# A change to a kernel

A Trainium2 kernel in raw Bass. Each change is traced through the code before it is run; then its result is given, and at the end why.

## The inputs

From the reference program:

~~~python
D_MODEL = 1024
BATCH = 1
SEQ = 256
DEPTH = 1
MEM_LEN = 256
EPS = 1e-6
M_HEADS = 4
M_DV = D_MODEL // 8
M_DQK = M_DV // 2
M_CONV = 4
M_CHUNK = 64
A_HEADS = 8
A_KV_HEADS = 2
A_DH = 64
WINDOW = 128
A_BLOCK = 128
X_HEADS = 4
X_DH = D_MODEL // X_HEADS
P_HEADS = 8
P_NKEYS = 128
P_EXPERTS = P_NKEYS * P_NKEYS
P_KEY_DIM = 128
P_TOPK = 16
P_TOKEN_BLOCK = 128
IN_SIZES = (M_HEADS * M_DQK, M_HEADS * M_DQK, M_HEADS * M_DV, M_HEADS * M_DV, M_HEADS, M_HEADS,
            A_HEADS * A_DH, A_KV_HEADS * A_DH, A_KV_HEADS * A_DH)
P_IN = sum(IN_SIZES)
MIX_WIDTH = M_HEADS * M_DV + A_HEADS * A_DH
DEPTH_2 = 2
SB_HEADS = 8
SB_HEAD_DIM = 64
SB_WIDTH = SB_HEADS * SB_HEAD_DIM
RET_HEADS = 4
RET_HEAD_DIM = 128
RET_WIDTH = RET_HEADS * RET_HEAD_DIM
EVEN_IN = 3 * SB_WIDTH + 4 * RET_WIDTH
GLA_HEADS = 4
GLA_DK = 128
GLA_DV = 256
GLA_K_WIDTH = GLA_HEADS * GLA_DK
GLA_V_WIDTH = GLA_HEADS * GLA_DV
GLA_GATE_RANK = 16
GLA_GATE_TAU = 16.0
D_FF = 2816
CONV_WIDTH = 3
def setup_inputs(seed=0):
    out = dict(first_inputs(seed))
    for name, value in second_inputs(seed + 1).items():
        if name != "x":
            out[name + "_2"] = value
    return out
def setup_inputs(seed=0):
    import zlib
    import numpy as np
    out = dict(_drawn_inputs(seed))
    spreads = {}
    factors = {'conv_b': 3.36,
     'b_igate': 64.0,
     'g_mhead': 4.32,
     'sinks': 2.995,
     'g_cross': 8.0,
     'g_mem': 8.0,
     'g_ffn': 31.894,
     'sb_q_gain_2': 8.0,
     'sb_k_gain_2': 8.0,
     'ret_out_gain_2': 4.913,
     'gla_b_alpha_2': 3.21,
     'gla_out_gain_2': 20.23,
     'ffn_conv_b_2': 8.0,
     'ffn_norm_g_2': 3.973}
    for name, (base, spread) in spreads.items():
        noise = np.random.default_rng([zlib.crc32(name.encode()), seed]).standard_normal(out[name].shape)
        drawn = base * np.exp(spread * noise) if base else spread * noise
        out[name] = __import__('jax').numpy.asarray(drawn.astype(out[name].dtype))
    for name, factor in factors.items():
        out[name] = (out[name] * factor).astype(out[name].dtype)
    return out
~~~

## The kernel

This version passes the check below. Parts that the changes do not touch are left out, as marked.

~~~python
from contextlib import ExitStack
import numpy as np
import concourse.bass as bass
from concourse import mybir
F32 = mybir.dt.float32
F32R = mybir.dt.float32r
U32 = mybir.dt.uint32
I32 = mybir.dt.int32
ALU = mybir.AluOpType
ACT = mybir.ActivationFunctionType
AX = mybir.AxisListType.X
P = 128
D = 1024
T = 256
TB = T // P
KD = D // P
EPS = 1e-6
RAW = 3
HIGH = 3
LOW = 2
SLOT = KD * 256
HALF = 64
NEG = -3.0e38
# ... lines 24 to 26 left out
UNIT = KD * P
RAW_U = 4
HIGH_U = 3
LOW_U = 2
GROUP = 4
SPLIT_FROM = P // GROUP
HOTS = 6
# ... lines 34 to 38 left out
SLOT_OF = {}
for _name, _n in WEIGHTS:
    SLOT_OF[_name] = sum(n for _, n in WEIGHTS[:[w for w, _ in WEIGHTS].index(_name)])
# ... lines 42 to 69 left out
def residual_turns(stage, n, first, begun=0):
    return [(stage, 2 - begun), (f"norm{n}", 1), (stage, 1), (f"norm{n}", 1), (stage, 1), (f"norm{n}", 1), (first, 1), (f"norm{n}", 1)]
SPREAD_AT = (20, 41)
def groups_of(q):
    def done(p):
        first, second = SPREAD_AT
# ... lines 76 to 79 left out
HALVED = [groups_of(q)[0] for q in range(SPREAD_AT[1] + 1, PAIRS) if groups_of(q)]
ORDER_OF = {g: i for i, g in enumerate(HALVED)}
def turns_of(g):
    first = g + sum(x < g for x in HALVED)
# ... lines 84 to 145 left out
def program(nc, t):
    with ExitStack() as ctx:
# ... lines 148 to 177 left out
        xmh = mixed("xmh", KD, T, dt=F32R)
# ... lines 179 to 185 left out
        whi = keep("whi", HIGH, SLOT, dt=F32R)
# ... lines 187 to 281 left out
        hi_u = units("hi_u", HIGH_U, UNIT, dt=F32R)
# ... lines 283 to 301 left out
        def pair_halves(q):
            return (chi0[:, :, :], clo0[:, :, :]) if q == 0 else (chi[:, q % 2, :, :], clo[:, q % 2, :, :])
# ... lines 304 to 368 left out
        normed = {0: (xh, xl), 1: (memh, meml), 2: (nh1, nl1), 3: (nh1, nl1), 4: halves_of[0], 5: halves_of[1], 6: halves_of[2], 7: halves_of[3]}
# ... lines 370 to 377 left out
        S = sem
# ... lines 379 to 468 left out
        def _(pe):
            cur = {}
            def open_(stage, i):
                bank, b, u = turn(stage, i)
                if u:
                    pe.wait_ge(bank_drained[b], u)
                cur["b"] = b
                return bank
            def close(ins):
                ins.then_inc(bank_full[cur["b"]], 1)
            def drained(stage, *which):
                for i in which:
                    _, b, u = turn(stage, i)
                    pe.wait_ge(bank_drained[b], u + 1)
            def slot(name, i, width=256, k=KD):
                n = SLOT_OF[name] + i
                pe.wait_ge(S("weights_split"), n + 1)
                return [w.rearrange("p (k n) -> p k n", k=k) for w in (whi[:, n % HIGH, :], wlo[:, n % LOW, :])]
            def freeing(ins):
                if cur.pop("free", False):
                    ins.then_inc(weights_used, 1)
                return ins
            def norm_T(n, src, i):
                bank = open_(f"norm{n}", i)
                for c in range(2):
                    for tb in range(TB):
                        a = (2 * i + c) * P
                        mm = pe.transpose(bank[:, c * T + tb * P:c * T + (tb + 1) * P], src[:, tb, a:a + P], ident)
                close(mm)
# ... lines 498 to 503 left out
            def three(out, lhs, rhs, first, last, skip=False):
                freeing(pe.matmul(out, lhs[0], rhs[0], start=first, stop=False, skip_group_check=skip))
                pe.matmul(out, lhs[0], rhs[1], start=False, stop=False, skip_group_check=skip)
                return pe.matmul(out, lhs[1], rhs[0], start=False, stop=last, skip_group_check=skip)
            def rows_of(n, i, bank, outs, w, src):
                drained(f"norm{n}", i)
                for out, lhs, rhs in outs:
                    for k in (2 * i, 2 * i + 1):
                        mm = three(out, lhs(w, src, k), rhs(w, src, k), k == 0 and out is outs[0][0], k == KD - 1, True)
                return mm
            def outs_T(bank):
                return [(bank[:, c * T:(c + 1) * T], lambda w, src, k, c=c: [p[:, k, c * P:(c + 1) * P] for p in w],
                         lambda w, src, k: [x[:, k, :] for x in src]) for c in range(2)]
            def outs_N(bank):
                return [(bank[:, tb * T:(tb + 1) * T], lambda w, src, k, tb=tb: [x[:, k, tb * P:(tb + 1) * P] for x in src],
                         lambda w, src, k: [p[:, k, :] for p in w]) for tb in range(TB)]
            def product_T(out, w, c0, src):
# ... lines 521 to 533 stand in the diff
            def chunk_T(stage, i, name, j, src):
                w = slot(name, j)
                bank = open_(stage, i)
                for c in range(2):
# ... lines 538 to 548 stand in the diff
            xm = (xmh, xml)
            pe.wait_ge(S("ident_loaded"), 16)
            for _ in range(6):
                pe.transpose(ps[7][:, 0:P], ident, ident)
            banks, of = [], []
            for i in range(4):
                banks.append(open_("norm0", i))
                of.append(cur["b"])
            for tb in range(TB):
                pe.wait_ge(S(f"x_loaded{tb}"), 16)
                for k in range(KD):
                    i, c = k // 2, k % 2
                    mm = pe.transpose(banks[i][:, c * T + tb * P:c * T + (tb + 1) * P], h[:, tb, k * P:(k + 1) * P], ident)
                    if tb and c:
                        cur["b"] = of[i]
                        close(mm)
            bank = open_("w_qk", 0)
            for i in range(4):
                if i < 3:
                    pe.wait_ge(S("first_low"), i + 1)
                    w = [x.rearrange("p (k n) -> p k n", k=KD) for x in (whi[:, 0, :], wlo[:, 0, :])]
                else:
                    w = slot("in", 0)
                mm = rows_of(0, i, bank, outs_T(bank), w, xn)
            close(mm)
            free_slot()
            bank = open_("w_qk", 1)
            for half in range(2):
                if half == 0:
                    pe.wait_ge(S("second_low"), 1)
                    w = [x.rearrange("p (k n) -> p k n", k=KD) for x in (whi[:, 1, :], wlo[:, 1, :])]
                else:
                    w = slot("in", 1)
                for c in range(2):
                    for k in range(4 * half, 4 * half + 4):
                        mm = three(bank[:, c * T:(c + 1) * T], [p[:, k, c * P:(c + 1) * P] for p in w], [x[:, k, :] for x in xn],
                                   k == 0 and c == 0, k == KD - 1, True)
            close(mm)
            free_slot()
            w = slot("in", 2)
            bank = open_("w_gk", 0)
            of = cur["b"]
# ... lines 591 to 593 left out
            cur["b"] = of
# ... lines 595 to 653 left out
            chunk("w_o", 1, "in", 9, xn)
            spread_roots(1)
            mem = normed[1]
# ... lines 657 to 693 left out
            for tb in range(TB):
                bank = open_("hmT", tb)
                for c in range(4):
                    mm = pe.transpose(bank[:, c * P:(c + 1) * P], hm[:, tb, c * P:(c + 1) * P], ident)
                close(mm)
# ... lines 699 to 710 stand in the diff
                if between:
                    between()
                    drained(stage, 3)
                    norm_T(n, h, 3)
                w = slot(*slot_of)
                bank = open_(first, 0)
                of = cur["b"]
                rows_of(n, 0, bank, outs(bank), w, normed[n])
                if not between:
                    drained(stage, 3)
                    norm_T(n, h, 3)
                for i in range(1, 4):
                    mm = rows_of(n, i, bank, outs(bank), w, normed[n])
                cur["b"] = of
                close(mm)
                free_slot()
            residual("res0", "out", 2, "xq", ("xq", 0), outs_T, between=lambda: chunk("xv", 1, "xv_b", 0, mem))
            for i in range(1, 4):
                chunk_T("xq", i, "xq", i, normed[2])
# ... lines 730 to 740 left out
            for i in range(2):
                chunk("xv", 2 + i, "xv_c", i, mem)
# ... lines 743 to 761 left out
            def key_products(tb, part):
                pe.wait_ge(S("keys_loaded"), 16)
                drained("pq", *range(4 * part, 4 * part + 4))
# ... lines 765 to 779 left out
            def unit(u):
                pe.wait_ge(S("unit_split"), u + 1)
                return hi_u[:, u % HIGH_U, :], low_unit(u)
            def unit_done(ins, u):
                if 0 < u < UNITS - 1:
                    ins.then_inc(S("unit_used"), 1)
                else:
                    freeing(ins)
# ... lines 788 to 824 left out
            for q in range(PAIRS):
                if q in SPREAD_AT:
# ... lines 827 to 829 left out
                    for i, src in enumerate((ef[:, tb, 0, :, :], ef[:, tb, 1, :, :], gate[:, tb, :])):
                        src = src if i == 2 else src.rearrange("p h k -> p (h k)")
                        mm = pe.transpose(bank[:, i * P:(i + 1) * P], src, ident)
                    close(mm)
                bank = open_("A", q)
                of = cur["b"]
# ... lines 836 to 842 left out
                cur["b"] = of
# ... lines 844 to 846 left out
            banks, of = [], []
            for i in range(4):
                banks.append(open_("peer", i))
                of.append(cur["b"])
            def up_half(c, w, half, tb):
                q, j = c // 2, c % 2
                tok = slice(tb * P, (tb + 1) * P)
                c_hi, c_lo = [x[:, j, tok] for x in pair_halves(q)]
                out, cs = banks[2 * half + tb][:, :], slice(half * 512, (half + 1) * 512)
                first = pe.matmul(out, c_hi, w[0][:, cs], start=(c == 0), stop=False)
                pe.matmul(out, c_hi, w[1][:, cs], start=False, stop=False)
                mm = pe.matmul(out, c_lo, w[0][:, cs], start=False, stop=(c == P - 1))
                if c == P - 1:
                    cur["b"] = of[2 * half + tb]
                    close(mm)
                return first
            for c in range(P - 2):
                if c % 2 == 0:
                    pe.wait_ge(S("coef_low"), c // 2 + 1)
                w = unit(P + c)
                for tb in range(TB):
                    for half in range(2):
                        mm = up_half(c, w, half, tb)
                        if tb + half == 0:
# ... lines 871 to 895 stand in the diff
                for tb in range(TB):
                    for q in range(2):
                        pe.wait_ge(S("sb_normed"), 2 * tb + q + 1)
# ... lines 899 to 946 left out
            def stick_values(g):
                drained("even", 12 + g)
                pe.wait_ge(S("sb_weights"), g + 1)
                bank = open_("sbout", g)
# ... lines 951 to 958 left out
            for i in range(14):
                if i:
                    chunk("even", i, "even", i, normed[4])
                if i == 5:
                    head_norms()
                elif i == 6:
                    stick_scores(0)
                elif i == 9:
# ... lines 967 to 969 left out
                elif i == 10:
                    retention_scores()
                elif i == 11:
                    retention_values()
                elif i == 12:
# ... lines 975 to 977 left out
            for tb in range(TB):
                bank = open_("rT", tb)
                for c in range(4):
                    mm = pe.transpose(bank[:, c * P:(c + 1) * P], sq4[:, tb, c * P:(c + 1) * P], ident)
# ... lines 982 to 988 stand in the diff
                    if i == 1:
                        spread_roots(5 + 2 * layer)
                banks, of = [], []
                for i in range(4):
                    banks.append(open_(res, i))
                    of.append(cur["b"])
                for i in range(11):
                    w = slot(f"down{layer}", i, D, 2)
                    pe.wait_ge(S("ffn_gated"), 22 * layer + 2 * i + 2)
                    for half in range(2):
                        for tb in range(TB):
                            if i == 10 and layer == 0 and half + tb == 2:
                                drained(res, 0, 1)
                                for q in range(2):
                                    norm_T(6, h, q)
                            for k in range(2):
                                kk = 2 * i + k
                                mm = three(banks[2 * half + tb][:, :], [x[:, kk, tb * P:(tb + 1) * P] for x in gated_of[layer]],
                                           [p[:, k, half * 512:(half + 1) * 512] for p in w], kk == 0, kk == 21)
                            if i == 10:
                                cur["b"] = of[2 * half + tb]
                                close(mm)
                    free_slot()
            ffn(0, "res3")
            w = slot("odd", 0)
            bank = open_("odd", 0)
            of = cur["b"]
            rows_of(6, 0, bank, outs_N(bank), w, normed[6])
            drained("res3", 2, 3)
            for i in range(2, 4):
                norm_T(6, h, i)
            rows_of(6, 1, bank, outs_N(bank), w, normed[6])
            w_ga = slot("odd", 1)
            ga = open_("ga", 0)
            of_ga = cur["b"]
            for i in range(2):
                rows_of(6, i, ga, outs_T(ga)[:1], w_ga, normed[6])
            for i in range(2, 4):
                mm = rows_of(6, i, bank, outs_N(bank), w, normed[6])
            cur["b"] = of
            close(mm)
            free_slot()
            for i in range(2, 4):
                mm = rows_of(6, i, ga, outs_T(ga)[:1], w_ga, normed[6])
            cur["b"] = of_ga
            close(mm)
            free_slot()
            def odd(i, between=None):
                w = slot("odd", 1 + i)
                bank = open_("odd", i)
                of = cur["b"]
# ... lines 1040 to 1055 left out
            pe.wait_ge(S("weights_hi"), n + 1)
            w_hi, w_lo = [w.rearrange("p (k n) -> p k n", k=KD) for w in (whi[:, n % HIGH, :], wlo[:, n % LOW, :])]
            bank = open_("odd", 1)
            of = cur["b"]
# ... lines 1060 to 1090 left out
            odd(5, between=scaled_heads)
            drained("glaT", 0, 1, 2, 3)
            pe.wait_ge(S("gla_scaled"), 6)
            for hd in range(4):
# ... lines 1095 to 1108 left out
                for tb in range(TB):
                    drained("gscore", 2 * hd + tb)
                    bank = open_("gout", 2 * hd + tb)
                    pe.matmul(bank[:, 0:T], aP[:, hd % 2, tb, :], v[tb], start=True, stop=False, skip_group_check=True)
                    for c in range(2):
                        ch = 2 * tb + c
                        o = HALF * c
                        if ch:
                            pe.wait_ge(S("state_ready"), 3 * hd + ch)
                            mm = pe.matmul(bank[o:o + HALF, 0:T], qgT[:, hd, ch * HALF:(ch + 1) * HALF],
                                           state[:, hd % 2, ch - 1, :], start=False, stop=True, skip_group_check=True)
# ... lines 1120 to 1126 left out
                        mm = pe.transpose(bank[:, c * P:(c + 1) * P], og[:, tb, k * P:(k + 1) * P], ident)
                    close(mm)
            def first_of_res4():
# ... lines 1130 to 1150 stand in the diff
            ffn(1, "res5")
        @block.scalar
        def _(act):
# ... lines 1154 to 1163 left out
            def drained(stage, *which):
                for i in which:
                    _, b, u = turn(stage, i)
                    act.wait_ge(bank_drained[b], u + 1)
# ... lines 1168 to 1175 left out
            def split_hi(n):
                act.wait_ge(loaded[n % RAW], 16 * (n // RAW + 1))
                if n >= HIGH:
                    act.wait_ge(weights_used, n - HIGH + 1)
                a(A(whi[:, n % HIGH, :], raw[:, n % RAW, :], ACT.Copy), S("weights_hi"))
            def point(m):
                if m + 2 < N_SLOTS and not BEFORE <= m + 2 < BEFORE + 2:
                    split_hi(m + 2)
            def norm_hi(n, i):
                bank = full(f"norm{n}", i)
# ... lines 1186 to 1192 stand in the diff
                for tb in range(TB):
                    ins = A(dst(tb), bank[:, tb * n:(tb + 1) * n], func, scale=r[:, tb:tb + 1])
                    if tb == 0:
                        a(ins)
                drain(ins, stage, i)
            def mix_hi(stage, i, c, tok):
                bank = full(stage, i)
                a(A(xmh[:, c:c + (2 if tok is None else 4), slice(0, T) if tok is None else slice(tok * P, (tok + 1) * P)],
                    bank[:, :].rearrange("p (c t) -> p c t", c=2 if tok is None else 4), ACT.Copy), S("high_made"))
# ... lines 1202 to 1206 left out
            for i, place in enumerate(QUARTERS):
                act.wait_ge(S("first_loaded") if i < 2 else loaded[0], 16)
                a(A(whi[:, 0, place], raw[:, 0, place], ACT.Copy), S("weights_hi") if i == 3 else S("first_high"))
# ... lines 1210 to 1212 left out
            for half in range(2):
                place = slice(half * SLOT // 2, (half + 1) * SLOT // 2)
                a(A(whi[:, 1, place], raw[:, 1, place], ACT.Copy), S("weights_hi") if half else S("second_high"))
# ... lines 1216 to 1257 left out
            for g in range(2):
                bank = full("mrow", g)
                for c in range(2):
                    hd = 2 * g + c
                    a(A(mE[:, hd, 0:T], bank[:, c * T:(c + 1) * T], ACT.Relu, bias=mcol[:, hd:hd + 1]))
                    last = A(mE[:, hd, T:T + P], bank[:, c * T + P:(c + 1) * T], ACT.Relu, bias=mcol[:, 4 + hd:5 + hd])
                    if c == 0:
                        a(last)
                drain(last, "mrow", g)
# ... lines 1267 to 1310 left out
            for tb in range(TB):
                mix_hi("hmT", tb, 0, tb)
# ... lines 1313 to 1318 left out
            def points(name, n=4):
                for i in range(n):
                    point(SLOT_OF[name] + i)
            def residual(stage, name, n, between=None):
                def squares_of(i):
                    drained(stage, i)
                    for tb in range(TB):
                        squares(h, tb, i, 4)
                for i in range(4):
                    point(SLOT_OF[name] + i)
                    if i:
                        squares_of(i - 1)
                        norm_hi(n, i - 1)
                if between:
                    squares_of(3)
                    between()
                    roots(n)
# ... lines 1336 to 1341 stand in the diff
            for i in range(4):
                point(SLOT_OF["xq"] + i)
                bank = full("xq", i)
# ... lines 1345 to 1356 left out
            for i in range(2):
                point(SLOT_OF["xv_c"] + i)
# ... lines 1359 to 1364 left out
            residual("res1", "xo", 3)
# ... lines 1366 to 1371 left out
            def unit_hi(u):
                act.wait_ge(S(f"unit_loaded{u % RAW_U}"), 16 * (u // RAW_U + 1))
                if u >= HIGH_U:
# ... lines 1375 to 1381 stand in the diff
                        unit_hi(u)
                bank = full("pq", i)
                drain(A(pqT[:, 2 * i:2 * i + 2, :], bank[:, :].rearrange("p (c t) -> p c t", c=2), ACT.Copy), "pq", i)
# ... lines 1385 to 1410 left out
            def coef_high(q):
# ... lines 1412 to 1414 left out
                a(A(by_block(pair_halves(q)[0]), spread_g[:, :, 2 * q:2 * q + 2, :], ACT.Copy), S("coef_high"))
# ... lines 1416 to 1529 left out
            mix_hi("sbout", 0, 0, None)
            for tb in range(TB):
                mix_hi("rT", tb, 4, tb)
# ... lines 1533 to 1539 stand in the diff
                    act.wait_ge(S("u_sum"), 22 * layer + m + 1)
                    if m >= 2:
                        drained(up, m - 2)
                    a(A(fs[:, s, :], fc[:, s, :], ACT.Silu), S("u_silu"))
                    if m:
                        drained(up, m - 1)
                        a(A(gated_of[layer][0][:, m - 1, :], gated[:, (m - 1) % 2, :], ACT.Copy), S("gated_high"))
                drained(up, 21)
                a(A(gated_of[layer][0][:, 21, :], gated[:, 1, :], ACT.Copy), S("gated_high"))
                for i in range(1, 11):
                    point(SLOT_OF[f"down{layer}"] + i)
            residual("res2", "even_out", 5)
# ... lines 1552 to 1559 left out
            point(SLOT_OF["odd"])
# ... lines 1561 to 1564 left out
            def odd_hi(i):
                split_hi(SLOT_OF["odd"] + 1 + i)
# ... lines 1567 to 1619 left out
            residual("res4", "odd_out", 7)
            ffn(1)
        @block.vector
        def _(dve):
            v = Steps(dve, S("vector_done"))
# ... lines 1625 to 1633 left out
            def drained(stage, *which):
                for i in which:
                    _, b, u = turn(stage, i)
                    dve.wait_ge(bank_drained[b], u + 1)
            def signal(name):
                dve.nop().then_inc(S(name), 1)
            def mean_squares(n):
                dve.wait_ge(S("squares"), TB * sum(PIECES[:n + 1]))
                ss = small[:, 0:8].rearrange("p (b i) -> p b i", b=TB)[:, :, 0:PIECES[n]]
                v(V.tensor_reduce(small[:, 8:10], ss, AX, ALU.add))
                v(V.tensor_scalar(small[:, 8:10], small[:, 8:10], 1.0 / D, EPS, ALU.mult, ALU.add), S("means"))
            def inv_root(n, means=True):
                if n > 1 and means:
                    mean_squares(n)
                dve.wait_ge(S("roots"), n + 1)
                r = root if n in BEHIND else mem_root
                v(V.reciprocal(r, small[:, 10:12]))
                if n == 4:
                    v(V.tensor_tensor(root, root, small[:, 20:22], ALU.mult))
                if n == 0:
                    v(V.tensor_scalar(window_root, root, HALF ** -0.5, None, ALU.mult))
                if n == 2:
                    v(V.tensor_scalar(cross_root, root, T ** -0.5, None, ALU.mult))
                signal("rooted" if n in BEHIND else "mem_rooted")
                if n in SPREADS:
                    for tb in range(TB):
                        v(V.tensor_scalar(diag[:, tb, :], ident, r[:, tb:tb + 1], None, ALU.mult), S("diag_made"))
# ... lines 1661 to 1670 stand in the diff
                        v(ins)
                drain(ins, f"norm{n}", i)
            def by_spread(dst, bank, stage, i, r=spread):
                drain(V.tensor_tensor(dst, bank[:, :].rearrange("p (c t) -> p c t", c=2),
                                      r[:, :].unsqueeze(1).to_broadcast([P, 2, T]), ALU.mult), stage, i)
            def split_lo(n, half=None):
                if half != 1:
                    dve.wait_ge(S("weights_hi"), n + 1)
                    if n >= LOW:
                        dve.wait_ge(weights_used, n - LOW + 1)
                place = slice(0, SLOT) if half is None else slice(half * SLOT // 2, (half + 1) * SLOT // 2)
                v(V.tensor_tensor(wlo[:, n % LOW, place], raw[:, n % RAW, place], whi[:, n % HIGH, place].bitcast(F32), ALU.subtract),
                  S("weights_split") if half != 0 else None)
            def point(m):
                if m + 1 < N_SLOTS and m + 1 != BEFORE:
                    split_lo(m + 1)
            def points(name, n=4):
                for i in range(n):
                    point(SLOT_OF[name] + i)
            order = [("wout", 0), ("wout", 1), ("hmT", 0), ("hmT", 1), ("xout", 0), ("xout", 1), ("xout", 2), ("xout", 3),
                     ("sbout", 0), ("rT", 0), ("rT", 1), ("sbout", 1), ("gT", 0), ("gT", 1), ("gT", 2), ("gT", 3)]
            def mix_lo(stage, i, c, tok):
                dve.wait_ge(S("high_made"), order.index((stage, i)) + 1)
                at = (slice(c, c + (2 if tok is None else 4)), slice(0, T) if tok is None else slice(tok * P, (tok + 1) * P))
                drain(V.tensor_tensor(xml[:, at[0], at[1]], turn(stage, i)[0][:, :].rearrange("p (c t) -> p c t", c=2 if tok is None else 4),
                                      xmh[:, at[0], at[1]].bitcast(F32), ALU.subtract), stage, i)
            def add_residual(stage, name, n, between=None):
                for i in range(4):
                    point(SLOT_OF[name] + i)
# ... lines 1700 to 1702 left out
                    if i:
                        norm_lo(n, i - 1)
                if between:
                    between()
                    norm_lo(n, 3)
                else:
                    split_lo(SLOT_OF[name] + 5, 0)
                    norm_lo(n, 3)
                    split_lo(SLOT_OF[name] + 5, 1)
# ... lines 1712 to 1726 left out
            for i, place in enumerate(QUARTERS):
                if i < 3:
                    dve.wait_ge(S("first_high"), i + 1)
                else:
                    dve.wait_ge(S("weights_hi"), 1)
# ... lines 1732 to 1735 left out
            for half in range(2):
# ... lines 1737 to 1739 left out
                else:
                    dve.wait_ge(S("weights_hi"), 2)
# ... lines 1742 to 1751 left out
            def conv(c):
                dve.wait_ge(S("conv_begun"), c + 1)
                for j in range(1, 4):
                    src, w = qkpad[:, c, j:j + T], col("conv_w", 4 * c + j)
# ... lines 1756 to 1835 left out
            split_lo(11)
            memory_keys(0)
            window_normalized(1)
            split_lo(12)
# ... lines 1840 to 1857 left out
            split_lo(13)
# ... lines 1859 to 1867 left out
                  S("mlstm_out") if tb else None)
            split_lo(14)
            memory_keys(2)
# ... lines 1871 to 1879 stand in the diff
            add_residual("res0", "out", 2, between)
            for i in range(4):
                point(SLOT_OF["xq"] + i)
            for tb in range(TB):
                for g in range(2):
                    bank = full("xscore", 2 * g + tb)
                    j = 4 * tb + 2 * g
# ... lines 1887 to 1899 stand in the diff
            signal("cross_done")
            def normed_x(j):
                x = tmp[:, j % 2, :].rearrange("p (c t) -> p c t", c=2)
# ... lines 1903 to 1915 left out
            def best8(which, tb, part, half, i):
                x, vals, _, n = lists(which, tb)
                for l in share(n, part, i):
                    last = V.max(vals[:, l, 8 * half:8 * half + 8], x[:, l, :])
                v(last)
            def places(which, tb, part, half, i):
                x, vals, idx, n = lists(which, tb)
                for l in share(n, part, i):
                    last = V.max_index(idx[:, l, 8 * half:8 * half + 8], vals[:, l, 8 * half:8 * half + 8], x[:, l, :])
                v(last)
            def strike(which, tb, part, i):
                x, vals, _, n = lists(which, tb)
                for l in share(n, part, i):
                    last = V.match_replace(x[:, l, :], vals[:, l, 0:8], x[:, l, :], NEG)
                v(last)
            def pick(tb, part, s_, which):
# ... lines 1932 to 1938 left out
                else:
                    of = i16f[:, 8 * part:8 * part + 8, :].rearrange("p (h s) k -> p h s k", s=2)[:, :, s_, :]
                    v(V.tensor_tensor(onehot[:, hs, :, :], onehot[:, hs, :, :], of.unsqueeze(2).to_broadcast([P, 4, 16, 16]), ALU.mult))
            def route(k, step):
# ... lines 1943 to 1957 left out
                elif step == 10:
                    of = v16[:, 8 * part:8 * part + 8, :].rearrange("p (h s) k -> p h s k", s=2)
# ... lines 1960 to 2011 left out
            def unit_lo(u):
                dve.wait_ge(S("unit_high"), u + 1)
# ... lines 2014 to 2017 left out
            def first_hots(g):
# ... lines 2019 to 2024 left out
                for j in range(GROUP):
                    at = GROUP * g + j
                    last = V.tensor_scalar(first_of(g)[:, j, :], cst("iota"), sel_T(0, at), sel_T(2, at),
# ... lines 2028 to 2040 left out
            def high_hots(g):
                if g == SPLIT_FROM:
                    gate_halves()
                for j in range(GROUP):
                    n = GROUP * ORDER_OF[g] + j
                    last = n - HOTS
                    if last >= 0 and last % 2:
                        full("G", turns_of(HALVED[last // GROUP])[last % GROUP // 2])
                    elif last >= 0:
                        dve.wait_ge(S("hot_used"), last // 2 + 1)
# ... lines 2051 to 2069 left out
            def coef_low(q):
                dve.wait_ge(S("coef_high"), q + 1)
                hi, lo = pair_halves(q)
                v(V.tensor_tensor(by_block(lo), spread_g[:, :, 2 * q:2 * q + 2, :], by_block(hi).bitcast(F32), ALU.subtract),
# ... lines 2074 to 2076 left out
            full("pq", 7)
            for q in range(PAIRS):
# ... lines 2079 to 2083 left out
                if q == PAIRS - 1:
                    last = turns_of(T // GROUP - 1)[-1]
                    drained("G", *range(last - 7, last + 1))
# ... lines 2087 to 2105 left out
            for half in range(2):
                split_lo(BEFORE, half)
                for tb in range(TB):
                    bank = full("peer", 2 * half + tb)
# ... lines 2110 to 2117 stand in the diff
            v(V.tensor_scalar(small[:, 16:18], small[:, 14:16], 1.0 / D, EPS, ALU.mult, ALU.add), S("final_means"))
            split_lo(BEFORE + 2)
            dve.wait_ge(S("final_roots"), 1)
            v(V.reciprocal(small[:, 20:22], small[:, 18:20]))
# ... lines 2122 to 2125 left out
            split_lo(BEFORE + 3)
            inv_root(4)
# ... lines 2128 to 2215 left out
            for hd in range(4):
                for tb in range(TB):
                    at = 288 + 2 * hd + tb
                    place = slice((hd % 2) * T + tb * P, (hd % 2) * T + (tb + 1) * P)
                    ins = V.scalar_tensor_tensor(out=sq4[:, tb, hd * P:(hd + 1) * P], in0=turn("rout", hd // 2)[0][:, place],
# ... lines 2221 to 2229 left out
            mix_lo("sbout", 0, 0, None)
            for tb in range(TB):
                mix_lo("rT", tb, 4, tb)
            mix_lo("sbout", 1, 2, None)
            add_residual("res2", "even_out", 5)
            def ffn(layer):
                up = f"up{layer}"
                def times(m):
                    dve.wait_ge(S("u_silu"), 22 * layer + m + 1)
                    drain(V.tensor_tensor(gated[:, m % 2, :], full(up, m)[:, T:2 * T], fs[:, m % 2, :], ALU.mult), up, m)
                def low(m):
# ... lines 2241 to 2250 stand in the diff
                        take_spread(5 + 2 * layer, spread)
                    v(V.tensor_tensor(upad[:, s_, 2:T + 2], full(up, m)[:, 0:T], spread[:, :], ALU.mult))
                    if m >= 2:
                        dve.wait_ge(S("u_silu"), 22 * layer + m - 1)
                    for j in range(3):
                        w = col(f"cw{layer}", 3 * m + j)
                        src = upad[:, s_, j:j + T]
                        if j == 0:
                            v(V.tensor_scalar(fc[:, s_, :], src, w, col(f"cb{layer}", m), ALU.mult, ALU.add))
                        else:
                            v(V.scalar_tensor_tensor(out=fc[:, s_, :], in0=src, scalar=w, in1=fc[:, s_, :],
                                                     op0=ALU.mult, op1=ALU.add), S("u_sum") if j == 2 else None)
                    if m >= 1:
                        times(m - 1)
                    if m >= 2:
                        low(m - 2)
# ... lines 2267 to 2277 stand in the diff
                    drain(V.scalar_tensor_tensor(out=piece, in0=bank[:, :], scalar=root[:, tb:tb + 1], in1=piece,
                                                 op0=ALU.mult, op1=ALU.add), "res3", 2 * half + tb)
                    if half and tb == 0:
                        norm_lo(6, 0)
            def odd(i):
                split_lo(SLOT_OF["odd"] + 1 + i)
            norm_lo(6, 1)
            odd(0)
            for i in range(2, 4):
                norm_lo(6, i)
            signal("odd_free")
            v(V.memset(gaT[0:32, :], 1.0), S("ga_ones"))
            mean_squares(6)
            odd(1)
            inv_root(6, False)
# ... lines 2293 to 2405 left out
def pack(inp):
# ... lines 2407 to 2417 left out
    def up(w):
# ... lines 2419 to 2422 left out
    order = np.concatenate([np.arange(hd * HALF, (hd + 1) * HALF) for c in range(4) for hd in (c, c + 4)])
# ... lines 2424 to 2477 left out
~~~

## The check

Each version is built for the chip and then run in the instruction-level simulator with its race detector on. The run must end, and the outputs must be finite and agree with the reference within bounds. A version can fail by a data race, a semaphore race, a deadlock, NaN or inf, wrong values, a read of memory that it has not written, or a refusal by the build. The simulator fills memory that was never written with NaN and refuses most reads of bytes that still belong to an earlier tile. The race detector takes semaphore waits and drains, with what follows from them, as order. Queue order serves between TensorE's matmuls and transposes, except in the row-tile case below; on another engine it does not order a compute instruction's write after an earlier compute instruction's read, whatever the distance. It also counts as data races, when nothing orders them, two engines on one PSUM bank and 32-partition quadrant, reads included; two matmuls from different row tiles of one tiling mode into one bank and quadrant; and two Pool instructions in which different Q7 cores both read or both write the same 16 partitions, the cores being counted from each operand's start partition. A wait on an engine's compute instruction covers its earlier compute instructions. Most reads of SBUF or PSUM bytes last written under another tensor's name are refused, padding included.

## Change 1, to the kernel above

~~~diff
--- before.py
+++ after.py
@@ -521,13 +521,13 @@
                 for k in range(KD):
                     mm = three(out, [p[:, k, c0:c0 + P] for p in w], [x[:, k, :] for x in src], k == 0, k == KD - 1)
                 return mm
-            def product(out, w, src, tb, ready={}):
+            def product(out, w, src, tb, ready={}, order=range(KD)):
                 n = out.shape[-1]
-                for k in range(KD):
+                for k in order:
                     for part in ready.get(k, ()):
                         drained(*part)
                     mm = three(out, [x[:, k, tb * P:(tb + 1) * P] for x in src], [p[:, k, 0:n] for p in w],
-                               k == 0, k == KD - 1)
+                               k == order[0], k == order[-1])
                 return mm
             def free_slot():
                 cur["free"] = True
@@ -538,11 +538,11 @@
                     mm = product_T(bank[:, c * T:(c + 1) * T], w, c * P, src)
                 close(mm)
                 free_slot()
-            def chunk(stage, i, name, j, src, ready={}):
+            def chunk(stage, i, name, j, src, ready={}, order=range(KD)):
                 w = slot(name, j)
                 bank = open_(stage, i)
                 for tb in range(TB):
-                    mm = product(bank[:, tb * T:(tb + 1) * T], w, src, tb, ready if tb == 0 else {})
+                    mm = product(bank[:, tb * T:(tb + 1) * T], w, src, tb, ready if tb == 0 else {}, order)
                 close(mm)
                 free_slot()
             xn = (xh, xl)
@@ -699,12 +699,16 @@
             chunk("xv", 0, "xv_a", 0, mem)
             drained("hmT", 0, 1)
             drained("wout", 0, 1)
-            def residual(stage, name, n, first, slot_of, outs, ready={}, between=None, opening=None):
+            def residual(stage, name, n, first, slot_of, outs, ready={}, order=range(KD), between=None, opening=None):
                 for i in range(4):
                     if i == 0 and opening:
-                        opening()
+                        finish = opening()
+                    elif i == 1 and opening:
+                        finish()
+                    elif i:
+                        chunk(stage, i, name, i, xm)
                     else:
-                        chunk(stage, i, name, i, xm, ready if i == 0 else {})
+                        chunk(stage, i, name, i, xm, ready, order)
                     if i:
                         drained(stage, i - 1)
                         norm_T(n, h, i - 1)
@@ -871,25 +875,38 @@
                             unit_done(mm, P + c)
             pe.wait_ge(S("coef_low"), P // 2)
             last = [unit(P + P - 2)]
-            for half in range(2):
-                for j in range(2):
-                    if half == 0 and j == 1:
-                        last.append(unit(P + P - 1))
-                    for tb in range(TB):
-                        if half + j + tb == 3:
-                            drained("peer", 0, 1)
-                            for i in range(2):
-                                norm_T(4, h, i)
-                        mm = up_half(P - 2 + j, last[j], half, tb)
-                        if half + j + tb == 0:
-                            unit_done(mm, P + P - 2)
+            for tb in range(TB):
+                mm = up_half(P - 2, last[0], 0, tb)
+                if tb == 0:
+                    unit_done(mm, P + P - 2)
+            pe.wait_ge(S("unit_high"), P + P)
+            hi = hi_u[:, (P + P - 1) % HIGH_U, 0:512]
+            for tb in range(TB):
+                for x in pair_halves(P // 2 - 1):
+                    pe.matmul(banks[tb][:, :], x[:, 1, tb * P:(tb + 1) * P], hi, start=False, stop=False)
+            last.append(unit(P + P - 1))
+            for tb in range(TB):
+                mm = pe.matmul(banks[tb][:, :], pair_halves(P // 2 - 1)[0][:, 1, tb * P:(tb + 1) * P], last[1][1][:, 0:512],
+                               start=False, stop=True)
+                cur["b"] = of[tb]
+                close(mm)
+            for j in range(2):
+                if j:
+                    drained("peer", 0, 1)
+                    for i in range(2):
+                        norm_T(4, h, i)
+                for tb in range(TB):
+                    up_half(P - 2 + j, last[j], 1, tb)
+            w = slot("even", 0)
+            bank = open_("even", 0)
+            of_even = cur["b"]
+            rows_of(4, 0, bank, outs_N(bank), w, normed[4])
             drained("peer", 2, 3)
             for i in range(2, 4):
                 norm_T(4, h, i)
-            w = slot("even", 0)
-            bank = open_("even", 0)
-            for i in range(4):
+            for i in range(1, 4):
                 mm = rows_of(4, i, bank, outs_N(bank), w, normed[4])
+            cur["b"] = of_even
             close(mm)
             free_slot()
             def head_norms():
@@ -982,7 +999,7 @@
                 close(mm)
             stick_values(1)
             residual("res2", "even_out", 5, "up0", ("up0", 0), outs_T,
-                     ready={0: [("sbout", 0)], 1: [], 4: [("rT", 0), ("rT", 1)], 5: [], 6: [], 7: [], 2: [("sbout", 1)], 3: []})
+                     ready={0: [("sbout", 0)], 4: [("rT", 0), ("rT", 1)], 2: [("sbout", 1)]}, order=(0, 1, 4, 5, 6, 7, 2, 3))
             def ffn(layer, res):
                 for i in range(1, 22):
                     chunk_T(f"up{layer}", i, f"up{layer}", i, normed[5 + 2 * layer])
@@ -1130,21 +1147,42 @@
                 w = slot("odd_out", 0)
                 bank = open_("res4", 0)
                 of = cur["b"]
-                def part(half, tb):
+                def part(bank, w, half, tb):
                     for k in range(4 * half, 4 * half + 4):
                         mm = three(bank[:, tb * T:(tb + 1) * T], [x[:, k, tb * P:(tb + 1) * P] for x in xm], [p[:, k, :] for p in w],
                                    k == 0 and tb == 0, k == KD - 1, True)
                     return mm
                 for tb in range(TB):
                     drained("gT", tb)
-                    part(0, tb)
+                    part(bank, w, 0, tb)
                 heads_T(1)
+                n = SLOT_OF["odd_out"] + 1
+                pe.wait_ge(S("weights_hi"), n + 1)
+                w_hi = whi[:, n % HIGH, :].rearrange("p (k n) -> p k n", k=KD)
+                second = open_("res4", 1)
+                of_second = cur["b"]
+                for tb in range(TB):
+                    for k in range(4):
+                        for x in xm:
+                            pe.matmul(second[:, tb * T:(tb + 1) * T], x[:, k, tb * P:(tb + 1) * P], w_hi[:, k, :],
+                                      start=(k + tb == 0 and x is xmh), stop=False, skip_group_check=True)
                 for tb in range(TB):
                     drained("gT", 2 + tb)
-                    mm = part(1, tb)
+                    mm = part(bank, w, 1, tb)
                 cur["b"] = of
                 close(mm)
                 free_slot()
+                def finish():
+                    w = slot("odd_out", 1)
+                    for tb in range(TB):
+                        for k in range(4):
+                            freeing(pe.matmul(second[:, tb * T:(tb + 1) * T], xmh[:, k, tb * P:(tb + 1) * P], w[1][:, k, :],
+                                              start=False, stop=False, skip_group_check=True))
+                        mm = part(second, w, 1, tb)
+                    cur["b"] = of_second
+                    close(mm)
+                    free_slot()
+                return finish
             odd(10)
             odd(11, between=lambda: heads_T(0))
             residual("res4", "odd_out", 7, "up1", ("up1", 0), outs_T, opening=first_of_res4)
@@ -1186,7 +1224,7 @@
                 for c in range(2):
                     k = 2 * i + c
                     a(A(normed[n][0][:, k, :], bank[:, c * T:(c + 1) * T], ACT.Copy, scale=gain(n, k)),
-                      S("norm_high") if c else None)
+                      S("norm_high"))
             def rooted(n):
                 act.wait_ge(S("rooted"), BEHIND.index(n) + 1)
             def by_token(dst, bank, func, stage, i, n=T, r=root):
@@ -1336,6 +1374,7 @@
                 norm_hi(n, 3)
                 if not between:
                     squares_of(3)
+                    point(SLOT_OF[name] + 4)
                     roots(n)
             residual("res0", "out", 2, lambda: point(SLOT_OF["xv_b"]))
             memory_values(1)
@@ -1375,7 +1414,8 @@
                     act.wait_ge(S("unit_used"), u - HIGH_U + 1)
                 a(A(hi_u[:, u % HIGH_U, :], raw_u[:, u % RAW_U, :], ACT.Copy), S("unit_high"))
             for i in range(8):
-                point(SLOT_OF["pq"] + i)
+                if i:
+                    point(SLOT_OF["pq"] + i)
                 if i == 7:
                     act.wait_ge(weights_used, BEFORE - 1)
                     for u in range(2):
@@ -1533,7 +1573,6 @@
             mix_hi("sbout", 1, 2, None)
             def ffn(layer):
                 up = f"up{layer}"
-                point(SLOT_OF[up])
                 for m in range(22):
                     s = m % 2
                     point(SLOT_OF[up] + m + 1)
@@ -1661,10 +1700,10 @@
             def take_spread(n, dst):
                 drain(V.tensor_copy(dst[:, :], full(f"spread{n}", 0)[:, 0:T]), f"spread{n}", 0)
             def norm_lo(n, i):
-                dve.wait_ge(S("norm_high"), 4 * n + i + 1)
                 bank = full(f"norm{n}", i)
                 for c in range(2):
                     k = 2 * i + c
+                    dve.wait_ge(S("norm_high"), 8 * n + k + 1)
                     ins = V.scalar_tensor_tensor(out=normed[n][1][:, k, :], in0=bank[:, c * T:(c + 1) * T], scalar=gain(n, k),
                                                  in1=normed[n][0][:, k, :].bitcast(F32), op0=ALU.mult, op1=ALU.subtract)
                     if c == 0:
@@ -1871,9 +1910,9 @@
             mix_lo("wout", 0, 4, None)
             mix_lo("wout", 1, 6, None)
             split_lo(15)
+            for tb in range(TB):
+                mix_lo("hmT", tb, 0, tb)
             memory_keys(3)
-            for tb in range(TB):
-                mix_lo("hmT", tb, 0, tb)
             def between():
                 point(SLOT_OF["xv_b"])
                 inv_root(2)
@@ -1887,13 +1926,14 @@
                     v(V.tensor_reduce(small[:, 208 + j:210 + j], bank[:, :].rearrange("p (h k) -> p h k", h=2), AX, ALU.max))
                 v(V.tensor_scalar(small[:, 208 + 4 * tb:212 + 4 * tb], small[:, 208 + 4 * tb:212 + 4 * tb],
                                   cross_root[:, tb:tb + 1], -1.0, ALU.mult, ALU.mult), S("cross_max"))
-            for tb in range(TB):
-                point(SLOT_OF["xv_c"] + tb)
+            point(SLOT_OF["xv_c"])
+            for tb in range(TB):
                 drained("xscore", tb, 2 + tb)
                 r = small[:, 216 + 4 * tb:220 + 4 * tb]
                 v(V.reciprocal(r, r))
                 x = xP[:, tb, :, :]
                 v(V.tensor_tensor(x, x, r.unsqueeze(2).to_broadcast([P, 4, T]), ALU.mult), S("cross_probs"))
+            point(SLOT_OF["xv_c"] + 1)
             for hd in range(4):
                 mix_lo("xout", hd, 2 * hd, None)
             add_residual("res1", "xo", 3)
@@ -2110,8 +2150,10 @@
                     piece = h[:, tb, half * 512:(half + 1) * 512]
                     ins = V.tensor_tensor(piece, bank[:, :], piece, ALU.add)
                     drain(ins, "peer", 2 * half + tb)
+                    if half and tb == 0:
+                        norm_lo(4, 0)
             signal("peer_added")
-            for i in range(4):
+            for i in range(1, 4):
                 norm_lo(4, i)
             split_lo(BEFORE + 1)
             dve.wait_ge(S("final_squares"), 2)
@@ -2241,10 +2283,13 @@
                     dve.wait_ge(S("gated_high"), 22 * layer + m + 1)
                     high, rest = gated_of[layer]
                     v(V.tensor_tensor(rest[:, m, :], gated[:, m % 2, :], high[:, m, :].bitcast(F32), ALU.subtract), S("ffn_gated"))
-                inv_root(5 + 2 * layer)
+                mean_squares(5 + 2 * layer)
+                point(SLOT_OF[up] + 1)
+                inv_root(5 + 2 * layer, False)
                 for m in range(22):
                     s_ = m % 2
-                    point(SLOT_OF[up] + m + 1)
+                    if m:
+                        point(SLOT_OF[up] + m + 1)
                     if m == 21:
                         point(SLOT_OF[f"down{layer}"] + 1)
                     if m == 0:
@@ -2267,11 +2312,12 @@
                 times(21)
                 low(20)
                 low(21)
-                for i in range(2, 11):
+                for i in range(2, 11 if layer else 10):
                     point(SLOT_OF[f"down{layer}"] + i)
             v(V.memset(upad[:, :, 0:2], 0.0))
             ffn(0)
             for half in range(2):
+                split_lo(SLOT_OF["odd"], half)
                 for tb in range(TB):
                     bank = full("res3", 2 * half + tb)
                     piece = h[:, tb, half * 512:(half + 1) * 512]
~~~

### Trace

1. Hunks in the diff's order.
   - `product`/`chunk`: a k `order`, which moves the start and stop flags.
   - `residual` on PE: `order` is passed on, and `opening()` returns `finish`, run at i == 1.
   - Peer tail: the last two units are reordered, and `even` 0 opens before norm4 2 and 3.
   - res2: the order is (0,1,4,5,6,7,2,3).
   - `first_of_res4`: bank `res4` 1 opens early, with a direct wait on `weights_hi`.
   - ACT `norm_hi`: `norm_high` is incremented for both c.
   - ACT: `point(name + 4)` moves before `roots`; the pq 0 and up 0 points are dropped.
   - DVE `norm_lo`: its wait becomes `8 * n + k + 1`, inside the c loop.
   - DVE: hmT before `memory_keys(3)`; the xv_c points move; `norm_lo(4, 0)` goes into the peer loop; the up + 1 point is earlier; the odd 0 split is halved inside the res3 loop.

2. k order for res2. `start` falls on k = 0 and `stop` on k = 3. Readiness is keyed 0 → sbout 0 (columns 0-1), 4 → rT (4-7), 2 → sbout 1 (2-3). These match `mix_hi("sbout", 0, 0, None)`, `mix_hi("rT", tb, 4, tb)` and `mix_hi("sbout", 1, 2, None)`. Each k is visited once, after its drain.

3. Peer tail. Does unit 255 get all three products in half 0? `for x in pair_halves(P // 2 - 1)` gives hi·hi and lo·hi, and the last matmul gives hi·low with `stop=True`. ACT's high half of unit 255 needs `unit_used` at 255 - 3 + 1 = 253. Unit 254's first matmul raises it to 254 at tb == 0, before `pe.wait_ge(S("unit_high"), P + P)`. In half 1, `up_half` runs for c = 126 and 127 on banks 2 and 3, and closes them at c = 127. The sums are complete.

4. `even` 0 before norm4 2 and 3. `slot("even", 0)` needs the second half of `split_lo(BEFORE, half)`, which DVE issues before it waits for peer 2. `rows_of(4, 0, ...)` needs norm4 0 drained, and DVE does that after peer 2. PE has already closed peer 2 and 3, so PE holds nothing back. Whether ACT runs `norm_hi(4, 0)` before any wait on `peer_added` lies in lines left out. `cur["b"] = of_even` restores the bank before `close`.

5. `first_of_res4`. xm columns 0 to 3 are read after `drained("gT", 0)` and `drained("gT", 1)`. Start is set only at k = 0, tb = 0, on `xmh`. It clears the bits of the whole bank, so tb = 1 overwrites where bits are clear, as the Trainium skill's PSUM page states. `finish` adds xmh·low for k 0-3 and all three products for k 4-7. Its low split needs the slot before `odd_out` 0 freed, which the first `part` matmul signals. The first matmul of `finish` carries the release of `odd_out` 0. No term is missing.

6. Moved points. `point(up)` is `split_hi(up + 2)`, needing `weights_used` at least up. The first matmul of `rows_of(n, 0, ...)` supplies it, and PE issues that before norm 3's transposes, on which ACT's preceding `norm_hi(n, 3)` waits. DVE's early `split_lo(up + 2)` needs slot up 0 released. `chunk_T(up, 1)` does that, and its own slot was split by `split_lo(SLOT_OF[name] + 5, 1)`. `mean_squares` comes first, so the roots can proceed. The loop skips m = 0, so nothing is split twice.

7. Layer 0's down points stop at i = 9, `split_lo(down + 10)`. Odd 0 is split in the res3 loop, and half 0 needs down 9 freed, which the first matmul of down 10 does. PE's `drained(res, 0, 1)` comes only after both half 0 banks close. The count of `weights_split` is unchanged. Moving hmT ahead of `memory_keys(3)` keeps the order of `order`. The xv_c + 1 point only moves later, past reciprocals that do not need it.

8. Norm handshake, run by hand for n = 0, i = 0. ACT's `norm_hi` takes `bank = full("norm0", 0)`. At c = 0 it reads `bank[:, 0:256]`, and the new line increments `norm_high` to 1. At c = 1 it reads `bank[:, 256:512]` and raises it to 2. The bank holds 512 fp32, 2 KiB, so both halves lie in one PSUM bank on all four quadrants.

9. DVE's `norm_lo(0, 0)` waits for the bank to be full, then `dve.wait_ge(S("norm_high"), 8 * n + k + 1)` with k = 0, so for 1. It then reads `in0=bank[:, 0:256]`. Question: does anything order this read against ACT's read at c = 1? ACT's c = 1 instruction is issued after c = 0 and waits on nothing of DVE's. DVE waits for the value 2 only before its own c = 1 instruction. Neither wait closes the pair.

10. Before the change the only increment came at c = 1, after both ACT reads, so DVE's reads of the bank followed both. Now ACT's second read and DVE's first can overlap in one bank. The columns are disjoint, but the Trainium skill's PSUM page says collisions go by bank and quadrant, reads against reads included, even at disjoint columns. The check counts exactly that as a data race.

11. A middle trip, n = 5, i = 2 (k = 4, 5): DVE waits for 45, which ACT's c = 0 posts, while ACT's c = 1 read posting 46 is unordered with DVE's c = 0 read. The last trip, n = 7, i = 3 (k = 6, 7), has waits 63 and 64 and the same gap. The counts are consistent, so the handshake itself does not hang. If DVE runs late the two reads may not overlap in time, but they still have no order.

12. Ranking. The unordered ACT/DVE reads of one norm bank appear wherever these helpers serve a norm, and norm0 near the start would meet them first. The unseen ACT order around `peer_added` could only matter much later. The forecast is a race report for a PSUM bank conflict between ScalarE at c = 1 and VectorE at c = 0.

Verdict before the run: it fails with a data race (chance of passing: 4 in 100).

### Result

The version failed with a data race.

~~~text
PsumBankConflict: PSUM bank conflict (core 0): Activation READ(bank0) and the earlier DVE READ(bank0) both use PSUM bank 0, partitions 0-31, and nothing orders them: the earlier instruction is DVE instruction #6 and engine Activation is only synchronized with DVE instructions through #3.
Prior Instruction I-18133 : DVE TensorScalarPtr wait:S[norm_high]>=1 out=[dt.float32r@xl_51_set:[[2048, 128], [1, 256]]] in=[dt.float32@bank0_set:[[512, 128], [1, 256]], dt.float32@cols_54_set:[[272, 128], [1, 1]], dt.float32@xh_50_set:[[2048, 128], [1, 256]]] op0=AluOpType.mult reverse0=False op1=AluOpType.subtract reverse1=False apply_transpose=False is_tensor_scalar_addr=False is_scalar_tensor_tensor=True is_tensor_tensor_scan=False negate_second_output=False  update:S[vector_done]++1
Current Instruction I-14294 : ACT Activation wait:S[norm_high]>=1 out=[dt.float32r@xh_50_set+256:[[2048, 128], [1, 256]]] in=[dt.float32@bank0_set+256:[[512, 128], [1, 256]], 0, dt.float32@cols_54_set+1:[[272, 128], [1, 1]], 0] func=ActivationFunctionType.Copy  update:S[norm_high]++1
~~~

## Trying a fix

Steps 9 and 10 found this fault. The message's DVE instruction #6, waiting for `norm_high` at 1, is the c = 0 read of bank 0; the Activation read at `bank0_set+256` is c = 1. DVE must wait until both ScalarE reads have finished.

~~~diff
--- before.py
+++ after.py
@@ -1225,5 +1225,5 @@
                     k = 2 * i + c
                     a(A(normed[n][0][:, k, :], bank[:, c * T:(c + 1) * T], ACT.Copy, scale=gain(n, k)),
-                      S("norm_high"))
+                      S("norm_high") if c else None)
             def rooted(n):
                 act.wait_ge(S("rooted"), BEHIND.index(n) + 1)
@@ -1701,8 +1701,8 @@
                 drain(V.tensor_copy(dst[:, :], full(f"spread{n}", 0)[:, 0:T]), f"spread{n}", 0)
             def norm_lo(n, i):
+                dve.wait_ge(S("norm_high"), 4 * n + i + 1)
                 bank = full(f"norm{n}", i)
                 for c in range(2):
                     k = 2 * i + c
-                    dve.wait_ge(S("norm_high"), 8 * n + k + 1)
                     ins = V.scalar_tensor_tensor(out=normed[n][1][:, k, :], in0=bank[:, c * T:(c + 1) * T], scalar=gain(n, k),
                                                  in1=normed[n][0][:, k, :].bitcast(F32), op0=ALU.mult, op1=ALU.subtract)
~~~

The only increment for a norm bank again comes with ScalarE's second read, and DVE waits for it before its first, in all eight norms. The counts agree: four per norm. The other reorderings stay. The main risk is a fault hidden behind norm0, likeliest at `norm_lo(4, 0)`, which now runs before `peer_added` against ScalarE lines left out. The other printed waits trace through, so a pass is likelier than not. Chance of passing: 82 in 100.

The patched version passed the check.

The pass confirms that the patch cures the race: both ScalarE reads of a norm bank end before VectorE's first. It gives up the intended overlap within a bank, and no other printed place needs mending. The forecast's "in all eight norms" rests on left-out lines for some norms, norm 1 among them. The reorderings passed together, none tested alone, and the patched version was not run on a chip.

## Why change 1 failed

The check and the Trainium skill's PSUM page give the deciding rule: two engines on one bank and quadrant need an order, even for reads of disjoint columns. Before the change, `S("norm_high") if c else None` and the wait for `4 * n + i + 1` supplied it.

The fault could also spoil a run on a chip: the page measured ScalarE-read against VectorE-read collisions giving error 1004 and mostly wrong data. This kernel on a chip: not run.

The trace in hindsight. The trace's verdict was right. Steps 8 to 10 decided it, and the reported pair is the one they named, in norm0, bank 0. Step 11's counts hold: 45 for n = 5, k = 4; 63 and 64 for n = 7, i = 3. Step 4 left ACT's order around `peer_added` open because its lines are left out. The failing run does not settle that, but the patched version keeps that peer tail and passed. The same pass supports, for the simulator only and for the hunks together, the closures in steps 2 to 7; the trace named no second fault.

To carry over. When a handshake between two engines that access PSUM is made finer, check whether the pieces share one bank and quadrant: disjoint columns do not separate one engine's next access from the other's first, even when both are reads.
